# A change to a kernel

A Trainium2 kernel in raw Bass. Each change is traced through the code before it is run; then its result is given, and at the end why.

## The inputs

From the reference program:

~~~python
D_MODEL = 1024
BATCH = 1
SEQ = 256
DEPTH = 2
CHUNK = 64
PE_DIM = 256
EPS = 1e-6
M_HEADS = 4
M_DK = 256
M_DV = 256
M_QK = M_HEADS * M_DK
M_V = M_HEADS * M_DV
CONV_K = 4
R_HEADS = 4
R_DK = 256
R_DV = 512
R_QK = R_HEADS * R_DK
R_V = R_HEADS * R_DV
ROPE_BASE = 10000.0
D_FF = 4 * D_MODEL
IN_SIZES = (M_QK, M_QK, M_V, M_V, M_HEADS, M_HEADS, R_QK, R_QK, R_V, R_V, D_MODEL, D_MODEL)
N_IN = M_QK * 2 + M_V * 2 + M_HEADS * 2 + R_QK * 2 + R_V * 2 + D_MODEL * 2
F_GATE_OFFSET = M_QK * 2 + M_V * 2 + M_HEADS
GLA_HEADS = 4
GLA_VW = D_MODEL // 2
GLA_DV = GLA_VW // GLA_HEADS
GLA_KW = GLA_VW // 2
GLA_DK = GLA_KW // GLA_HEADS
GLA_LORA = 16
GLA_TAU = 16.0
GLA_CHUNK = 64
RWKV_W = D_MODEL - GLA_VW
RWKV_HEAD = 64
RWKV_HEADS = RWKV_W // RWKV_HEAD
RWKV_W_LORA = 32
RWKV_A_LORA = 32
RWKV_G_LORA = 96
RWKV_LNX_EPS = 64e-5
ATT_HEADS = 8
ATT_HEAD = D_MODEL // ATT_HEADS
IDX_HEADS = 8
IDX_DIM = 64
TOPK_MAX = 256
Q_BLOCK = 128
ROPE_THETA = 10000.0
NEG = -1e30
def setup_inputs(seed=0):
    out = dict(first_inputs(seed))
    for name, value in second_inputs(seed + 1).items():
        if name != "x":
            out[name + "_2"] = value
    return out
def setup_inputs(seed=0):
    import zlib
    import numpy as np
    out = dict(_drawn_inputs(seed))
    spreads = {}
    factors = {'conv_b': 5.812,
     'norm3_g': 3.933,
     'gla_a_b_2': 4.439,
     'gla_norm_g_2': 4.668,
     'rwkv_w2_2': 8.0,
     'rwkv_a0_2': 3.334,
     'rwkv_lnx_g_2': 2.856,
     'rwkv_lnx_b_2': 5.013}
    for name, (base, spread) in spreads.items():
        noise = np.random.default_rng([zlib.crc32(name.encode()), seed]).standard_normal(out[name].shape)
        drawn = base * np.exp(spread * noise) if base else spread * noise
        out[name] = __import__('jax').numpy.asarray(drawn.astype(out[name].dtype))
    for name, factor in factors.items():
        out[name] = (out[name] * factor).astype(out[name].dtype)
    return out
~~~

## The kernel

This version passes the check below. Parts that the changes do not touch are left out, as marked.

~~~python
from contextlib import ExitStack
import numpy as np
import concourse.bass as bass
from concourse import mybir
F32 = mybir.dt.float32
F32R = mybir.dt.float32r
U32 = mybir.dt.uint32
ALU = mybir.AluOpType
ACT = mybir.ActivationFunctionType
AXX = mybir.AxisListType.X
P = 128
D = 1024
S = 256
# ... lines 14 to 28 left out
           ("ffb1", 4, 2), ("ffb2", 2, 4), ("peg", 2, 2)]
CHUNK, TILE = {}, {}
_c = _t = 0
for _name, _n, _per in ORDER_A:
    for _i in range(_n):
        CHUNK[_name, _i] = _c
        TILE[_name, _i] = _t
        _c, _t = _c + 1, _t + _per
CHUNKS_A, TILES_A = _c, _t
PER_CHUNK = {_name: _per for _name, _n, _per in ORDER_A}
assert CHUNKS_A % 2 == 0 and TILES_A % RAW == 0
BY_ACT = ("mqk", "rqk", "ffa1", "ffb1")
TAKEN = []
for _name, _n, _ in ORDER_A:
    for _i in range(_n):
        TAKEN.append((_name in BY_ACT, 1 + sum(a == (_name in BY_ACT) for a, _ in TAKEN)))
ROW_OF = {}
ROW_CHUNK = []
for _name, _n, _gains in (("mv", 2, 0), ("mo", 2, 1), ("gm", 2, 0), ("rv", 4, 0), ("rg", 4, 1), ("gr", 2, 0), ("ffb2", 2, 0)):
    for _i in range(_n):
        ROW_OF[_name, _i] = len(ROW_CHUNK)
        ROW_CHUNK += [CHUNK[_name, _i]] * (1 + _gains)
ROWS_A = len(ROW_CHUNK)
GAIN_ROWS = {ROW_OF[_name, _i] + 1: _n + _i + 1 for _name, _n, _of in (("mo", 0, 2), ("rg", 2, 4)) for _i in range(_of)}
RROW = 4
assert ROWS_A % RROW == 0
COL = {}
_c = 0
for _name, _n in (("norm1", 8), ("norm2", 8), ("norm3", 8), ("bmqk", 16), ("brqk", 16), ("convw", 64), ("convb", 16),
                  ("bff1", 32), ("gatew", 64)):
    COL[_name] = _c
    _c += _n
COLS_A = _c
T_H, T_YM, T_YR, T_MG, T_H2, T_H3 = 0, 4, 8, 16, 20, 24
CONST_A = {}
_c = 0
for _name, _n in (("cum", P), ("ones", P), ("mask", P), ("decay", HEADS * 384), ("cos", S), ("sin", S), ("headsel", HEADS * P),
                  ("one", 1)):
    CONST_A[_name] = (_c, _n)
    _c += _n
CONSTS_A = _c
CHUNK_T = 64
LEVELS = 6
CONST_B = {}
_c = 0
for _name, _n in (("same_head", P), ("upto", P), ("strict_upto", 2 * CHUNK_T), ("diag2", 2 * P),
                  ("levels", LEVELS * CHUNK_T), ("eye64", CHUNK_T), ("level0_t", CHUNK_T), ("keep", S), ("half", 2),
                  ("iota", P), ("causal", TT * S), ("cos128", TT * 64), ("sin128", TT * 64),
                  ("ln_eps", 1), ("lnx_eps", 1), ("one", 1)):
    CONST_B[_name] = (_c, _n)
    _c += _n
CONSTS_B = _c
CONST_EVEN = CONST_B["iota"][0]
CONST_LEAD = CONST_B["cos128"][0]
SMALL = 64
LEAD = 496
EVEN, EVEN_OUT, ODD, ODD_OUT = 0, 12, 148, 156
PEER_Q, PEER_UV = (16, 160), (20, 164)
TILES_B = 292
ALPHA = (2 * LAYERS) ** 0.25
LN_EPS, LNX_EPS = 1e-5, 64e-5
GH, GDK, GDV = 4, 64, 128
RH, RN = 8, 64
EW = 512
AH, AD = 8, 128
IH, ID = 8, 64
SELECT = 64
KEYS, PH, PK = 128, 8, 16
JH = KEYS // 2
PAIRS = JH // 2
GT = 4
HOT = 3
GROUPS = S // GT
EXPERT_PAIRS = 2 * PAIRS
HELD = 48
EARLY = EXPERT_PAIRS - HELD
HELD_J = 2 * HELD
LATE_J = KEYS - HELD_J
SETS = 16
SET_GROUPS = GROUPS // SETS
# ... lines 109 to 116 stand in the diff
for _p in range(FIRST_GATED, LAST_GATED + 1):
    _units = (7, UNITS - 1) if _p == FIRST_GATED else (3, 9) if _p == LAST_GATED else (4, 9, UNITS - 1)
    GROUPS_IN[_p] = [(_u, _g + _i) for _i, _u in enumerate(_units)]
    _g += len(_units)
assert _g == GROUPS
PAIRS_BEFORE = {_h: _p + (_u == UNITS - 1) for _p in GROUPS_IN for _u, _h in GROUPS_IN[_p]}
PAIR_OF = {_h: _p for _p in GROUPS_IN for _, _h in GROUPS_IN[_p]}
TOKENS_BEFORE = [GT * sum(PAIRS_BEFORE[_h] <= _p for _h in range(GROUPS)) for _p in range(EXPERT_PAIRS)]
WEIGHED = [_p for _p in range(EXPERT_PAIRS) if TOKENS_BEFORE[_p]]
def mid_groups(p):
    return [g for u, g in GROUPS_IN.get(p, ()) if u < UNITS - 1]
def end_groups(p):
    return [g for u, g in GROUPS_IN.get(p, ()) if u == UNITS - 1]
def hidden_at(p):
    return p if p < HELD else p + EARLY
def output_at(o):
    return HELD + o if o < EARLY else EXPERT_PAIRS + o
def expert_at(q):
    if q < HELD or EXPERT_PAIRS <= q < EXPERT_PAIRS + EARLY:
        n = q if q < HELD else q - EARLY
        return "hidden", n, n if n < PAIRS else n + PAIRS
    n = q - HELD if q < EXPERT_PAIRS else q - EXPERT_PAIRS
    return "output", n, n + PAIRS if n < PAIRS else n + 2 * PAIRS
ECOL = {}
_c = 0
for _name, _n in (("mu_side", 2), ("mu", 12), ("gla_a_b", 2), ("w0", 4), ("a0", 4), ("k_k", 4), ("k_a", 4), ("r_k", 4)):
    ECOL[_name] = _c
    _c += _n
ECOLS = _c
ORDER_B = [("gqk", EVEN, 1, "act"), ("gv", EVEN + 2, 1, "act"), ("gg", EVEN + 4, 1, "act"), ("r", EVEN + 6, 1, "act"),
           ("k", EVEN + 8, 1, "act"), ("v", EVEN + 10, 1, "act"), ("eout", EVEN_OUT, 2, "dve"), ("pq0", PEER_Q[0], 2, "act"),
           ("oqi", ODD, 1, "dve"), ("okv", ODD + 2, 1, "dve"), ("oq", ODD + 4, 2, "dve"), ("oout", ODD_OUT, 2, "dve"),
           ("pq1", PEER_Q[1], 2, "act")]
CHUNK_B, TILE_B, READ_B = {}, {}, []
for _name, _t, _n, _by in ORDER_B:
    for _i in range(_n):
# ... lines 153 to 159 stand in the diff
for _t in range(TILES_B):
    _by = _t in MIX_LO_BY_POOL or any(_t - _first in LO_BY_POOL for _first in PEER_UV)
    _counts[_by] += 1
    LO_COUNT[_t] = (_by, _counts[_by])
LORA = 1024
G2, W2 = (slice(0, 96), slice(0, EW)), (slice(96, 128), slice(0, EW))
GA2, A2 = (slice(0, 32), slice(EW, EW + 256)), (slice(32, 64), slice(EW, 2 * EW))
EROW = {"gla_g": slice(0, GDV), "lnx_g": slice(GDV, GDV + EW), "lnx_b": slice(GDV + EW, GDV + 2 * EW)}
EROWS = GDV + 2 * EW
HALVES = tuple(slice(t * P, (t + 1) * P) for t in range(TT))
FT = EW // P
GP = GH // 2
CH = P // CHUNK_T
A_LAYER = {"conv_done": 8, "decay_ready": 4, "ff_hi": 8, "ff_lo": 8, "floor_ready": 1, "fm_ready": 1, "gate_mm": 5,
           "gated": 14, "gi_ready": 1, "gw_split": 2, "gz_ready": 1, "half_done": 3, "hstd_ready": 2, "lf_ready": 1,
           "lnf_ready": 1, "m_ready": 1, "merged_ready": 2, "mmask_ready": 4, "pe_mm": 1, "read_act": 16, "read_dve": 28,
           "rqk_ready": 4, "ry_read": 4, "score_done": 8, "sq_ready": 8, "stats_ready": 2, "std_ready": 6, "t_hi": 28,
           "t_lo": 28, "tap_ready": 8, "trans_done": 28, "weighed_ready": 8, "xn_ready": 6, "y_done": 8, "y_ready": 6}
def steps(*names):
    return {name: i + 1 for i, name in enumerate(names)}
EVEN_PE = steps("side", "la", "w", "a", "g", "scores", "keys", "kv", "o")
EVEN_ACT = steps("side", "gates", "lnexp", "w", "a", "decays", "keys", "copied", "std")
EVEN_DVE = steps("side", "la", "cumsum", "decayed", "scores", "states", "gla")
CHUNKS = TT * CH
LEVEL_STEPS = [f"{s}{n}" for n in range(LEVELS) for s in "xd"]
RW_PE = steps("bonus", "norm", "nat", "lr", "x0", *LEVEL_STEPS[2:], "z", "y")
RW_ACT = steps("decays", "norm", "nat", "z", "std")
RW_DVE = steps("cumsum", "bonus", "norm", "tilde", "lr", *LEVEL_STEPS, "stats")
ODD_PE = steps("it", "index0", "index1", "qt0", "qt1", "L00", "L10", "qt2", "qt3", "L01", "L11", "T00", "T01", "T10", "T11",
               "O00", "O10", "O01", "O11")
ODD_ACT = steps("it", "index0", "index1", "qt0", "qt1", "qt2", "qt3", "E00", "E01", "E10", "E11", "C00", "C01", "C10", "C11")
ODD_DVE = steps("turned", "kib", "rope", "G00", "G01", "G10", "G11", "N00", "N01", "N10", "N11")
UNITS_BY_HEADS = ((0, 0), (1, 0), (0, 1), (1, 1))
class Order:
    def __init__(self, eng, own):
        self.eng, self.own, self.count = eng, own, {}
    def __call__(self, ins, signal=None):
        s = self.own if signal is None else signal
        self.count[s] = self.count.get(s, 0) + 1
        ins.then_inc(s, 1)
        self.eng.wait_ge(s, self.count[s])
    def also(self, ins):
        self.count[self.own] = self.count.get(self.own, 0) + 1
        ins.then_inc(self.own, 1)
    def done(self, signal):
        self.count[signal] = self.count.get(signal, 0) + 1
        self.eng.sem_inc(signal, 1)
    def settle(self):
        self.eng.wait_ge(self.own, self.count[self.own])
class Common:
    def __init__(self, nc, ctx, weights):
        def sb(name, shape, dt=F32):
            return ctx.enter_context(nc.sbuf_tensor(name, shape, dt))
        def sem(name):
            return ctx.enter_context(nc.semaphore(name))
        self.weights = weights
        self.raw = sb("raw", [P, RAW, TW])
        self.w_hi = sb("w_hi", [P, SPLIT, TW], F32R)
        self.w_lo = sb("w_lo", [P, SPLIT, TW], F32R)
        self.x = sb("x", [P, TT, D])
        self.lead = sb("lead", [P, LEAD])
        self.act_hi = sb("act_hi", [P, KD, S], F32R)
        self.act_lo = sb("act_lo", [P, KD, S], F32R)
        self.ident = self.lead[:, 0:P]
        self.small = self.lead[:, P:P + SMALL]
        self.const_lead = self.lead[:, P + SMALL:P + SMALL + CONSTS_B - CONST_LEAD]
        self.psum = [ctx.enter_context(nc.psum_tensor(f"bank{b}", [P, CW], F32)) for b in range(8)]
        self.raw_loaded = [sem(f"raw_loaded{r}") for r in range(RAW)]
        self.hi_ready = sem("hi_ready")
        self.lo_ready = sem("lo_ready")
        self.tile_used = sem("tile_used")
        self.x_ready = sem("x_ready")
        self.out_stored = sem("out_stored")
def first_block(nc, ctx, m, x_in, rows, cols, bgate, p_t, w_pe, final_row, identity, consts_a):
    raw, w_hi, w_lo, x, act_hi, act_lo, ident, psum = m.raw, m.w_hi, m.w_lo, m.x, m.act_hi, m.act_lo, m.ident, m.psum
    raw_loaded, hi_ready, lo_ready, tile_used, x_ready = m.raw_loaded, m.hi_ready, m.lo_ready, m.tile_used, m.x_ready
    def sb(name, shape, dt=F32, stack=ctx):
        return stack.enter_context(nc.sbuf_tensor(name, shape, dt))
    def sem(name):
        return ctx.enter_context(nc.semaphore(name))
# ... lines 240 to 1122 left out
def second_block(nc, ctx, m, base, erows, ecols, lora_w, side_w, keys, ln_rows, consts_b, spill, out):
    raw, w_hi, w_lo, x, act_hi, act_lo, ident, psum = m.raw, m.w_hi, m.w_lo, m.x, m.act_hi, m.act_lo, m.ident, m.psum
    raw_loaded, hi_ready, lo_ready, tile_used = m.raw_loaded, m.hi_ready, m.lo_ready, m.tile_used
    V, A = nc.vector, nc.scalar
    total = base + TILES_B
    def sb(name, shape, dt=F32, stack=ctx):
        return stack.enter_context(nc.sbuf_tensor(name, shape, dt))
# ... lines 1130 to 1181 left out
    kp = sb("kp", [P, FT, S], F32, rw)
    kt = sb("kt", [P, FT, S], F32, rw)
    cw = sb("cw", [P, FT, S], F32, rw)
    pm = sb("pm", [P, FT, S], F32, rw)
    bt = sb("bt", [P, FT, S], F32, rw)
    ar = sb("ar", [P, FT, 2, S], F32, rw)
    lrb = sb("lrb", [P, TT, 2, FT, 2, CHUNK_T], F32, rw)
    lrk = sb("lrk", [P, TT, 2, FT, 2, CHUNK_T], F32, rw)
    dt_ = sb("dt_", [P, TT, 2, FT, CHUNK_T], F32, rw)
    s_all = sb("s_all", [P, CHUNKS - 1, FT, P], F32, rw)
    gap3 = sb("gap3", [P, TT * EW + FT], F32, rw)
    rnorm = sb("rnorm", [P, TT, RH], F32, rw)
    rstat = sb("rstat", [P, TT, RH, 2], F32, rw)
    rkind = sb("rkind", [P, FT, 2], F32, rw)
    bonus = sb("bonus", [P, TT, RH], F32, rw)
    r6 = sb("r6", [P, RH, 6], F32, rw)
    rw.close()
    even.close()
    def by_half(buf):
        return buf[:, :, :].rearrange("p f s -> p (f s)").rearrange("p (t e f s) -> p t e f s", t=TT, e=2, f=FT)
    def nat_of(buf):
        return buf[:, :, :].rearrange("p f s -> p (f s)").rearrange("p (t n) -> p t n", t=TT)
    sq = sgw
    nat = {"a": nat_of(cw), "b": nat_of(pm), "k": nat_of(pinv), "v": nat_of(sgw)}
    dd, xx = by_half(asig), by_half(kk)
    zz, tat, uu = nat_of(asig), bt, nat_of(kt)
    norm = ymix[:, :, EW:2 * EW]
    fade = [nat_of(buf)[:, t, :].rearrange("p (f s) -> p f s", f=FT) for buf, t in ((kp, 0), (kp, 1), (kk, 0))]
    centred = nat_of(cw)
    odd = ExitStack()
    ln_row_mix = sb("ln_row_mix", [P, 2, D], F32, odd)
    qn = sb("qn", [P, TT, D], F32, odd)
    qin_ = sb("qidx", [P, TT, IH * ID], F32, odd)
    kn = sb("kn", [P, TT, AD], F32, odd)
    vn = sb("vn", [P, TT, AD], F32, odd)
    kid = sb("kid", [P, TT, 2 * ID], F32, odd)
    wi = sb("wi", [P, TT, IH], F32, odd)
    rtmp = sb("rtmp", [P, 2, CW // 2], F32, odd)
    q_t = sb("q_t", [P, AH, S], F32, odd)
    qi_t = sb("qi_t", [P, IH // 2, S], F32, odd)
    k_t = sb("k_t", [P, S], F32, odd)
    kib = sb("kib", [P, 2 * S], F32, odd)
    rel = sb("rel", [P, TT, IH, S], F32, odd)
    score = sb("score", [P, TT, S], F32, odd)
    madd = sb("madd", [P, TT, S], F32, odd)
    logit = sb("logit", [P, AH, S], F32, odd)
    pt = sb("pt", [P, AH, TT, P], F32, odd)
    amax = sb("amax", [P, TT, AH], F32, odd)
    asum = sb("asum", [P, TT, AH], F32, odd)
    top8 = sb("top8", [P, 8], F32, odd)
    logit_at, pt0 = (rel[:, 0, :, 0:P], logit), rel[:, 0, :, P:S]
    odd.close()
    peer = ExitStack()
    hid = sb("hid", [P, HELD_J, S], F32, peer)
    pairs_of = lambda n, count: hid[:, 2 * n:2 * n + 2 * count, :]
    ss = tuple(pairs_of(32 + 4 * t, 4).rearrange("p j s -> p (j s)").rearrange("p (c n) -> p c n", n=KEYS) for t in range(TT))
    pq, keys_sb = pairs_of(40, 4), pairs_of(44, 4)
    hot = pq.rearrange("p h s -> p (h s)").rearrange("p (h k a) -> p h k a", h=PH, k=PK)
    late = pairs_of(0, EARLY).rearrange("p j s -> p (j s)").rearrange("p (s j t) -> p s j t", s=SETS, j=LATE_J)
    ijg = sb("ijg", [P, 3, S], F32, peer)
    gating = ExitStack()
    hot_i = sb("hot_i", [P, HOT, GT, KEYS], F32, gating)
    hot_j = sb("hot_j", [P, HOT, GT, KEYS], F32, gating)
    staged = sb("staged", [P, 2, LATE_J, SET_T], F32, gating)
    gating.close()
    choosing = ExitStack()
    tops = sb("tops", [P, 2 * PH, PK], F32, choosing)
    topi = sb("topi", [P, 2 * PH, PK], U32, choosing)
    topf = sb("topf", [P, 2 * PH, PK], F32, choosing)
    best = sb("best", [P, TT, PH, PK], F32, choosing)
    pos = sb("pos", [P, PH, PK], U32, choosing)
    posab = sb("posab", [P, 2, PH * PK], U32, choosing)
    posf = sb("posf", [P, 2, PH * PK], F32, choosing)
    sel = sb("sel", [P, TT, 3, PH * PK], F32, choosing)
    gsum = sb("gsum", [P, TT * PH], F32, choosing)
    choosing.close()
    summing = ExitStack()
    c_hi = sb("c_hi", [P, 2, 2 * S], F32R, summing)
    c_lo = sb("c_lo", [P, 2, 2 * S], F32R, summing)
    ln_row_ffn = sb("ln_row_ffn", [P, 2, D], F32, summing)
# ... lines 1262 to 1268 stand in the diff
    ln_rows_at = (ln_row_mix, ln_row_ffn, ln_row_mix, ln_row_ffn)
    buffer = {}
    before = {}
    holder = {}
    for _k in range(total):
        places = [_k - base - uv for uv in PEER_UV if 0 <= _k - base - uv < TRIPLE]
        buffer[_k] = places[0] % 3 if places else _k % SPLIT
        before[_k] = holder.get(buffer[_k])
        holder[buffer[_k]] = _k
    def hi_of(k):
        return w_hi3[:, :] if buffer[k] == SPLIT else w_hi[:, buffer[k], :]
    def lo_of(k):
        return w_lo3[:, :] if buffer[k] == SPLIT else w_lo[:, buffer[k], :]
    act_own, dve_own = sem("b_act_own"), sem("b_dve_own")
    b_const = sem("b_const")
    side_loaded = sem("side_loaded")
    even_loaded = sem("even_loaded")
    ln_loaded = sem("ln_loaded")
    lo_pool = sem("lo_pool")
    iota_ready = sem("iota_ready")
    keys_loaded = sem("keys_loaded")
    x_ready = m.x_ready
    tr_done = sem("b_tr_done")
    tr_hi = sem("b_tr_hi")
    tr_lo = sem("b_tr_lo")
    half_done = sem("b_half_done")
    side_hi_ready, side_lo_ready = sem("side_hi_ready"), sem("side_lo_ready")
    read_act, read_dve = sem("b_read_act"), sem("b_read_dve")
    shifted_done = sem("shifted_done")
    even_pe, even_act, even_dve = sem("even_pe"), sem("even_act"), sem("even_dve")
    rw_pe, rw_act, rw_dve = sem("rw_pe"), sem("rw_act"), sem("rw_dve")
    rw_out = sem("rw_out")
    chain_pe, chain_dve = sem("chain_pe"), sem("chain_dve")
    odd_pe, odd_act, odd_dve = sem("odd_pe"), sem("odd_act"), sem("odd_dve")
    att_hi, att_lo = sem("att_hi"), sem("att_lo")
    ln_var, ln_std = sem("ln_var"), sem("ln_std")
    s_done, s_read = sem("s_done"), sem("s_read")
    best_ready = sem("best_ready")
    exp_ready = sem("exp_ready")
    sel_ready = sem("sel_ready")
    sel_t, ijg_ready = sem("sel_t"), sem("ijg_ready")
    hot_eq = sem("hot_eq")
    hot_ready = sem("hot_ready")
    gates_done = sem("gates_done")
    gates_read = sem("gates_read")
    applied = sem("applied")
    weighed = sem("weighed")
    spilled = [sem(f"spilled{b}") for b in range(2)]
    reloaded = sem("reloaded")
    gelu_ready = sem("gelu_ready")
    c_hi_ready, c_lo_ready = sem("c_hi_ready"), sem("c_lo_ready")
    out_stored = m.out_stored
    def normed(n, t):
        return TT + TT * n + t + 1
    def wait_read(eng, c):
        by, count = READ_B[c]
        eng.wait_ge(read_act if by == "act" else read_dve, count)
    def wait_lo(eng, k):
        by_pool, count = LO_COUNT[k - base] if k >= base else (False, k + 1)
        eng.wait_ge(lo_pool if by_pool else lo_ready, count)
    block = ctx.enter_context(nc.Block())
    @block.sync
    def _(sp):
        def stream(first, end, source):
            for k in range(first, end):
                wait_lo(sp, k - RAW)
                sp.dma_start(raw[:, k % RAW, :], m.weights[source + k - first]).then_inc(raw_loaded[k % RAW], 16)
        at = base + RAW
        for layer in range(LAYERS):
            first = base + PEER_UV[layer]
            stream(at, first, at)
            for q in range(2 * EXPERT_PAIRS):
                k = first + q
                stream(k, k + 1, first + expert_at(q)[2])
                for s in range(SETS):
# ... lines 1344 to 1349 stand in the diff
                                sp.wait_ge(spilled[b], 16 * (SETS // 2) * (layer + 1))
                        sp.wait_ge(c_lo_ready, EXPERT_PAIRS * layer + s + 1)
                        sp.dma_start(pairs_of(s, 1).rearrange("p j s -> p (j s)"), spill[s]).then_inc(reloaded, 16)
            at = first + 2 * EXPERT_PAIRS
        stream(at, total, at)
        for t in range(TT):
            sp.wait_ge(x_ready, normed(2 * LAYERS - 1, t))
            sp.dma_start(out[:, t, :], x[:, t, :]).then_inc(out_stored, 16)
        sp.wait_ge(out_stored, 16 * TT)
    @block.gpsimd
    def _(pool):
        pool.dma_start(side_raw[:, :, :], side_w).then_inc(side_loaded, 16)
        pool.dma_start(const_even[:, :], consts_b[:, 0:CONST_EVEN]).then_inc(b_const, 16)
        pool.dma_start(const_rest[:, :], consts_b[:, CONST_EVEN:CONST_LEAD]).then_inc(b_const, 16)
        pool.dma_start(const_lead, consts_b[:, CONST_LEAD:CONSTS_B]).then_inc(b_const, 16)
        pool.dma_start(lora[:, :], lora_w).then_inc(even_loaded, 16)
        pool.dma_start(ecol[:, :], ecols).then_inc(even_loaded, 16)
        pool.dma_start(erow[:, :], erows.partition_broadcast(P)).then_inc(even_loaded, 16)
        def ln_load(n):
            pool.dma_start(ln_rows_at[n][:, 0, :], ln_rows[2 * n].partition_broadcast(P)).then_inc(ln_loaded, 16)
            pool.dma_start(ln_rows_at[n][:, 1, :], ln_rows[2 * n + 1].partition_broadcast(P)).then_inc(ln_loaded, 16)
        def lo(k):
            pool.wait_ge(hi_ready, k + 1)
            nc.gpsimd.tensor_tensor(lo_of(k), raw[:, k % RAW, :], hi_of(k).bitcast(F32), ALU.subtract).then_inc(lo_pool, 1)
        pool.wait_ge(rw_pe, TT * RW_PE["z"])
        for k in MIX_LO_BY_POOL:
            lo(base + k)
        pool.wait_ge(tr_lo, 8)
        ln_load(0)
        pool.dma_start(keys_sb, keys[0]).then_inc(keys_loaded, 16)
        def peer_layer(layer):
            first, g0 = base + PEER_UV[layer], GROUPS * layer
            def weigh(g):
                pool.wait_ge(hot_eq, g0 + g + 1)
                at = hot_j[:, g % HOT, :, :]
                nc.gpsimd.tensor_tensor(at, at, ijg[:, 2, g * GT:(g + 1) * GT].unsqueeze(2).broadcast_to([P, GT, KEYS]), ALU.mult).then_inc(hot_ready, 1)
            for q in range(FIRST_GATED):
                if q in LO_BY_POOL:
                    lo(first + q)
            for g in range(HOT):
                weigh(g)
            for p in range(FIRST_GATED, LAST_GATED + 1):
                for g in mid_groups(p):
                    if g + HOT < GROUPS:
                        weigh(g + HOT)
                if p + 2 in LO_BY_POOL:
                    lo(first + p + 2)
                for g in end_groups(p):
                    if g + HOT < GROUPS:
                        weigh(g + HOT)
            pool.wait_ge(gates_done, GROUPS * (layer + 1))
            for b in range(2):
                pool.wait_ge(spilled[b], 16 * (SETS // 2) * (layer + 1))
            ln_load(2 * layer + 1)
        peer_layer(0)
        pool.wait_ge(x_ready, normed(1, TT - 1))
        ln_load(2)
        pool.wait_ge(att_lo, 2 * TT)
        pool.dma_start(keys_sb, keys[1]).then_inc(keys_loaded, 16)
        peer_layer(1)
    @block.tensor
    def _(pe):
        mm = nc.tensor.matmul
        def halves_of(ki, split):
            if split is not None and ki % 2 == 0:
                pe.wait_ge(tr_lo, split + ki // 2 + 1)
        wide_ident = ident.unsqueeze(1).broadcast_to([P, CW // P, P])
        def warm(bank, n):
            for _ in range(n):
                mm(psum[bank][:, :], ident, wide_ident, start=True, stop=True)
        def natural(name, i, tiles=(0, 1), split=None, half=None):
            c, k0 = CHUNK_B[name, i], base + TILE_B[name, i]
            if c >= 2:
                wait_read(pe, c - 2)
            for j in tiles:
                k = k0 + j
                pe.wait_ge(hi_ready, k + 1)
                apart = half is not None and j == 1
                for group in [(t,) for t in range(TT)] if apart else [tuple(range(TT))]:
                    for kk_ in range(KB):
# ... lines 1430 to 1672 left out
        def peer_layer(layer, split):
# ... lines 1674 to 1742 left out
            for p in range(HELD):
                hidden(p)
                if p == SELECTED:
# ... lines 1746 to 1753 left out
            for p in range(HELD, EXPERT_PAIRS):
# ... lines 1755 to 1838 left out
    def _(act):
# ... lines 1840 to 1961 left out
        def peer_layer(layer, t0):
# ... lines 1963 to 1987 left out
            def stage(g):
# ... lines 1989 to 1993 left out
                if n == 0 and s > 1:
                    act.wait_ge(spilled[s % 2], 16 * (SETS // 2 * layer + s // 2))
                A.activation(staged[:, s % 2, :, n * GT:(n + 1) * GT], src[:, HELD_J:KEYS, :], ACT.Copy).then_inc(gates_read, 1)
            def upper(o):
# ... lines 1998 to 2002 left out
                if o in (WEIGHED[0], HELD):
                    act.wait_ge(weighed, w0 + WEIGHED.index(HELD - 1 if o < HELD else EXPERT_PAIRS - 1) + 1)
                if o < HELD:
                    A.activation(c_hi[:, o % 2, :].rearrange("p (j s) -> p j s", j=2), pairs_of(o, 1), ACT.Copy).then_inc(c_hi_ready, 1)
                else:
                    n = 2 * (o - HELD)
                    A.activation(c_hi[:, o % 2, :].rearrange("p (j s t) -> p s j t", j=2, s=SETS), late[:, :, n:n + 2, :], ACT.Copy).then_inc(c_hi_ready, 1)
            split_hi(tile + 2)
            for q in range(2 * EXPERT_PAIRS):
                kind, n, _ = expert_at(q)
                if kind == "hidden":
                    for g in mid_groups(n):
                        stage(g)
                    if n == LAST_GATED:
# ... lines 2017 to 2028 left out
                if q == SELECTED - 2:
                    act.wait_ge(best_ready, layer + 1)
                    do(A.activation(best[:, :, :, :], best[:, :, :, :], ACT.Exp), exp_ready)
                if q == SELECTED:
# ... lines 2033 to 2084 left out
    def _(dve):
# ... lines 2086 to 2342 left out
        def peer_layer(layer, t0):
# ... lines 2344 to 2407 left out
            def weigh(p):
                dve.wait_ge(gelu_ready, p0 + p + 1)
                if p < HELD:
                    n = TOKENS_BEFORE[p]
                    at, src = pairs_of(p, 1)[:, :, 0:n], psum[4 + p % 2][:, :].rearrange("p (j s) -> p j s", j=2)[:, :, 0:n]
                else:
                    if p == HELD:
                        dve.wait_ge(reloaded, 16 * SETS * (layer + 1))
                    n = 2 * (p - HELD)
                    at, src = late[:, :, n:n + 2, :], psum[4 + p % 2][:, :].rearrange("p (j s t) -> p s j t", j=2, s=SETS)
                V.tensor_tensor(at, src, at, ALU.mult).then_inc(weighed, 1)
            def lower(o):
                dve.wait_ge(c_hi_ready, p0 + o + 1)
                if o < HELD:
                    halves = lambda ap: ap.rearrange("p (j s) -> p j s", j=2)
                    src = pairs_of(o, 1)
                else:
                    halves = lambda ap: ap.rearrange("p (j s t) -> p s j t", j=2, s=SETS)
                    n = 2 * (o - HELD)
# ... lines 2427 to 2436 left out
            split_lo(tile + FIRST_GATED)
# ... lines 2438 to 2440 left out
            for q in range(FIRST_GATED - 1, 2 * EXPERT_PAIRS):
                kind, n, _ = expert_at(q)
                if kind == "hidden":
                    for g in mid_groups(n):
                        apply(g)
                    if n == LAST_GATED:
                        lower(0)
                        lower(1)
                if q + 2 not in LO_BY_POOL and q < 2 * EXPERT_PAIRS - 1:
# ... lines 2450 to 2586 left out
def program(nc, x_in, weights, rows, cols, bgate, p_t, w_pe, final_row, identity, consts_a, erows, ecols, lora_w, side_w, keys, ln_rows,
            consts_b, out):
    ctx = ExitStack()
    with ctx:
        m = Common(nc, ctx, weights)
        spill = nc.dram_tensor("spill", (SETS, P, LATE_J * SET_T), F32, kind="Internal").ap()
# ... lines 2593 to 2732 left out
~~~

## The check

Each version is built for the chip and then run in the instruction-level simulator with its race detector on. The run must end, and the outputs must be finite and agree with the reference within bounds. A version can fail by a data race, a semaphore race, a deadlock, NaN or inf, wrong values, a read of memory that it has not written, or a refusal by the build. The simulator fills memory that was never written with NaN and refuses most reads of bytes that still belong to an earlier tile. The race detector takes semaphore waits and drains, with what follows from them, as order. Queue order serves between TensorE's matmuls and transposes, except in the row-tile case below; on another engine it does not order a compute instruction's write after an earlier compute instruction's read, whatever the distance. It also counts as data races, when nothing orders them, two engines on one PSUM bank and 32-partition quadrant, reads included; two matmuls from different row tiles of one tiling mode into one bank and quadrant; and two Pool instructions in which different Q7 cores both read or both write the same 16 partitions, the cores being counted from each operand's start partition. A wait on an engine's compute instruction covers its earlier compute instructions. Most reads of SBUF or PSUM bytes last written under another tensor's name are refused, padding included.

## Change 1, to the kernel above

~~~diff
--- before.py
+++ after.py
@@ -109,8 +109,8 @@
 SET_T = SET_GROUPS * GT
 GATE_BANKS = (6, 7, 1, 2, 3)
 TRIPLE = 21
-FIRST_GATED, LAST_GATED = 25, 46
-SELECTED = 23
+FIRST_GATED, LAST_GATED = 26, 47
+SELECTED = FIRST_GATED - 2
 UNITS = 2 * KD
 GROUPS_IN = {}
 _g = 0
@@ -153,7 +153,7 @@
         CHUNK_B[_name, _i] = len(READ_B)
         TILE_B[_name, _i] = _t + 2 * _i
         READ_B.append((_by, 1 + sum(b == _by for b, _ in READ_B)))
-LO_BY_POOL = set(range(2, 25)) | set(range(27, HELD, 2))
+LO_BY_POOL = set(range(2, FIRST_GATED)) | set(range(FIRST_GATED + 2, HELD, 2))
 MIX_LO_BY_POOL = (EVEN_OUT, EVEN_OUT + 1)
 LO_COUNT = {}
 _counts = {True: 0, False: LAYERS * TILES_A}
@@ -1262,7 +1262,7 @@
     summing.close()
     peer.close()
     triple = ExitStack()
-    under = sb("under", [P, (FIRST_GATED - 1) * 2 * S], F32, triple)
+    under = sb("under", [P, (FIRST_GATED - 2) * 2 * S], F32, triple)
     w_hi3 = sb("w_hi3", [P, TW], F32R, triple)
     w_lo3 = sb("w_lo3", [P, TW], F32R, triple)
     triple.close()
@@ -1344,6 +1344,7 @@
                     if q == PAIR_OF[SET_GROUPS * s + SET_GROUPS - 1] + RAW + 1:
                         sp.wait_ge(gates_read, GROUPS * layer + SET_GROUPS * (s + 1))
                         sp.dma_start(spill[s], staged[:, s % 2, :, :].rearrange("p j t -> p (j t)")).then_inc(spilled[s % 2], 16)
+                for s in range(SETS):
                     if q == output_at(s) + RAW:
                         if s == 0:
                             for b in range(2):
~~~

### Trace

1. Hunks, in order.
   - Constants: FIRST_GATED/LAST_GATED go from 25/46 to 26/47, and SELECTED from 23 to 24. GROUPS_IN, PAIR_OF, PAIRS_BEFORE, TOKENS_BEFORE and WEIGHED all move.
   - LO_BY_POOL: becomes 2..25 plus 28,30..46. This touches LO_COUNT, lo_pool and lo_ready.
   - `under`: its factor goes from FIRST_GATED-1 to FIRST_GATED-2. It places w_hi3 and w_lo3.
   - Sync queue: the reload test gets its own `for s` loop. It touches spilled, gates_read, c_lo_ready and reloaded.

2. Group table. UNITS = 16. Pair 26 takes groups 0,1; pairs 27..46 take three each (2..61); pair 47 takes 62,63. The total is 64, so `assert _g == GROUPS` holds. PAIRS_BEFORE[0] = 26, [1] = 27, [61] = 47, [63] = 47. TOKENS_BEFORE[26] = 4 and TOKENS_BEFORE[47] = 256. WEIGHED is 26..63. A count of 256 for a pair below HELD is not new: pairs 46 and 47 both had it.

3. Does each lo tile have exactly one producer, in LO_COUNT order?
   - Pool: `for q in range(FIRST_GATED)` gives 2..25; then `p + 2 in LO_BY_POOL` gives 28 at p=26, 30 at p=28, and 46 at p=44.
   - Vector: `split_lo(tile + FIRST_GATED)` gives 26. The loop starts at q=25 and its condition gives 27, then 29 at q=27, 47 at q=45, 48 at q=46.
   - Both sequences ascend with no gap or duplicate. The split_lo line under the condition is left out, but the condition names q+2.

4. Does `under` move the third buffer? (26-2)*2*256 floats is 24*512 = 49152 bytes, the same as (25-1)*512*4. w_hi3 still begins at hid pair 24. It holds tiles up to q=20, and pair 24's result cannot exist until hidden(24), which follows hidden(20) on TensorE. Pair 25 is now a plain pair and is written later still. No shift.

5. Sync queue, first trip. Group 3 is in pair 27, so store 0 is at q = 28+RAW. Middle: group 31 is in pair 36, so store 7 is at 37+RAW. Group 59 is in pair 46, so store 14 is at 47+RAW. Group 63 is in pair 47, so store 15 is at 48+RAW.

6. `output_at(0) + RAW` is also 48+RAW. In the old single loop, s=0 would wait for `spilled[b]` at 128*(layer+1) before store 15 was issued, and spilled[1] would stop at 7 stores. Does the new form still do that? No: the first loop runs all s, issuing store 15, and only then does the second reach reload 0. Spilled[1] then reaches 8*16 = 128.

7. Can the wait for gates_read = 64 block its own producers? The Sync queue has streamed through tile 48+RAW by then. stage(63) needs hidden(47)'s gate matmuls and tile 47, already present. stage(60), s=15, waits spilled[1] ≥ 112, met by store 13 (group 55, pair 44, q=45+RAW). Issuing store 13 requires lo of tile 45, made by Vector at q=43. No cycle.

8. Semaphore sharing: store 15 increments spilled[1] only after gates_read 64, hence after ACT's wait for 112. All stores through 13 finished before that wait passed, so another DMA's increments cannot fill it.

9. Reload safety: reload 0 writes hid pair 0 after c_lo_ready 64*layer+1. lower(0) waits c_hi_ready from upper(0), so both reads precede the write. Reload 15 stays at 63+RAW and `weigh(48)` waits reloaded 256*(layer+1). DRAM reads follow both full spilled waits.

10. LAST_GATED now equals HELD-1. Vector at q=47 applies 62 and 63, then calls lower(0) and lower(1), all before output 0. There are no end groups at 47. Could output writes meet gate banks 1,2,3? The output wait is left out, but output 0 consumes c_lo from lower(0), after apply(63) on the same engine. ACT's matching lines after `if n == LAST_GATED` are left out.

11. Overlays: c_hi and c_lo take bytes 0..8191 after ijg, over hot_i and part of hot_j; staged is at 12288..16383, under ln_row_ffn only. So a later store 15 matters just for ln_load, and Pool waits gates_done and both spilled totals first.

12. Selection: exp at q=22, transposes after hidden(24), first gates in pair 26. The gap of two pairs is kept. Pool's lo(25) needs only hi 25 before the first weigh. Upper(26) waits index(47)+1 = 22 weighed increments, pairs 26..47, correct.

13. Forecast: the riskiest access is store 15 meeting reload 0 at q=48+RAW. The second `for s in range(SETS):` line closes it. The remaining doubt is in unseen lines around the q=47/48 boundary. A pass is expected.

Verdict before the run: it passes the check (chance of passing: 85 in 100).

### Result

The version passed the check.

## Why change 1 passed

A near version failed with a data race:

~~~text
RaceCondition: Single-core race (core 0)
WRITE(w_lo3) without proper synchronization with prior op READ(hid) which is DVE instruction #1248, but this WRITE is only synchronized with DVE instructions through #1237.
Prior Instruction I-28963 : DVE MaxIndex wait:S[b_dve_own]>=210 out=[dt.uint32@topi_set+8:[[256, 128], [1, 8]]] in=[dt.float32@tops_set+8:[[256, 128], [1, 8]], dt.float32@hid_set+16384:[[24576, 128], [1, 128]]]  update:S[b_dve_own]++1
[cut]
~~~

From that version to this one:

~~~diff
--- before.py
+++ after.py
@@ -1263,5 +1263,5 @@
     peer.close()
     triple = ExitStack()
-    under = sb("under", [P, (FIRST_GATED - 1) * 2 * S], F32, triple)
+    under = sb("under", [P, (FIRST_GATED - 2) * 2 * S], F32, triple)
     w_hi3 = sb("w_hi3", [P, TW], F32R, triple)
     w_lo3 = sb("w_lo3", [P, TW], F32R, triple)
@@ -1345,4 +1345,5 @@
                         sp.wait_ge(gates_read, GROUPS * layer + SET_GROUPS * (s + 1))
                         sp.dma_start(spill[s], staged[:, s % 2, :, :].rearrange("p j t -> p (j t)")).then_inc(spilled[s % 2], 16)
+                for s in range(SETS):
                     if q == output_at(s) + RAW:
                         if s == 0:
~~~

The placement of `w_hi3` and `w_lo3` was the easiest thing to break. `triple` reuses the space of `peer`, so `under` decides which `hid` bytes they cover. With `FIRST_GATED` at 26, `(FIRST_GATED - 2) * 2 * S` is 24*512 = 12288 elements, the address of the passing kernel. The scores `ss` start at `pairs_of(32 + 4 * t, 4)`, element 16384.

The near version kept `FIRST_GATED - 1`: 12800 elements, 512 further on. Its message shows a write of `w_lo3` against a DVE MaxIndex still reading `hid_set+16384`, 128 elements of `ss[0]`. The write was ordered only through DVE #1237, the read being #1248. Hence `w_lo3` reached past 16384. `TW` is not printed; the two results fit 2048, where `w_lo3` ends exactly at 16384 now and at 16896 there. The deciding rule, from the check and the message, is that a write needs an order after an earlier read of the same bytes.

The second `for s in range(SETS):` guards another place: store 15 and reload 0 both fall at q = 48+RAW. In one loop, reload 0 would wait for `spilled[1]` at 128 before store 15 was issued, likely a hang (the near version also had the one loop, but its message reports only the race).

On a chip. No chip run of this version is shown, and a pass in the simulator leaves that open.

The trace in hindsight. The forecast was right. Step 4 decided the address: 24*512 floats, 49152 bytes, the same as before. Its reason was incomplete: it weighed only pairs 24 and 25 and did not mention `ss` at pairs 32 to 39, which the near run shows to be the neighbour at risk. Step 6 closed the store-before-reload order correctly, from printed lines. Steps 3 and 10 touched left-out lines: the `split_lo` call, the output wait and ACT's lines after `if n == LAST_GATED`. The pass settles the doubt at the q = 47/48 boundary for the simulator.

To carry over. When a constant that sizes a padding tensor is moved, recompute the address of each overlaid buffer behind it, and compare both its start and its end with every view still being read, not only with the data at its start.
